# A change to a kernel

A Trainium2 kernel in Tile. Each change is traced through the code before it is run; then its result is given, and at the end why.

## The inputs

From the reference program:

~~~python
D_MODEL = 2048
BATCH = 1
SEQ = 256
DEPTH = 1
GRID_W = 64
HEAD_DIM = 128
NA_HEADS = 4
NA_WIN_R = 8
NA_WIN_C = 16
DA_HEADS = 4
DA_QK_DIM = 64
DA_V_DIM = 2 * DA_QK_DIM
DA_BLOCK = 128
GDN_HEADS = 8
GDN_DK = 128
GDN_DV = 128
GDN_CONV = 5
GDN_CHUNK = 64
N_BRANCHES = 3
FFN_HIDDEN = (((8 * D_MODEL + 2) // 3 + 255) // 256) * 256
RMS_EPS = 1e-6
NA_W = NA_HEADS * HEAD_DIM
DA_QK_W = DA_HEADS * 2 * DA_QK_DIM
DA_V_W = DA_HEADS * DA_V_DIM
GDN_K_W = GDN_HEADS * GDN_DK
GDN_V_W = GDN_HEADS * GDN_DV
GDN_CONV_CH = 2 * GDN_K_W + GDN_V_W
IN_SIZES = (NA_W, NA_W, NA_W, DA_QK_W, DA_QK_W, DA_V_W, GDN_K_W, GDN_K_W, GDN_V_W, GDN_V_W, 2 * GDN_HEADS, 2 * GDN_HEADS)
IN_WIDTH = sum(IN_SIZES)
kernel_name = "hybrid_natten_diffattn_gdn_block"
_drawn_inputs = setup_inputs
def setup_inputs(seed: int = 0) -> dict:
    key = jax.random.key(seed)
    ks = jax.random.split(key, 32)
    f32 = jnp.float32
    L, D = DEPTH, D_MODEL
    def nrm(k, shape, scale):
        return jax.random.normal(k, shape, f32) * scale
    dt = jnp.exp(jax.random.uniform(ks[18], (L, 2, GDN_HEADS), f32, math.log(1e-3), math.log(1e-1)))
    return {
        "x": nrm(ks[0], (BATCH, SEQ, D), 1.0),
        "c": nrm(ks[1], (BATCH, D), 1.0),
        "ada_w": nrm(ks[2], (L, D, 6 * D), 0.5 * D ** -0.5),
        "ada_b": nrm(ks[3], (L, 6 * D), 0.02),
        "norm1_g": 1.0 + nrm(ks[4], (L, D), 0.02),
        "norm2_g": 1.0 + nrm(ks[5], (L, D), 0.02),
        "w_in": nrm(ks[6], (L, D, IN_WIDTH), D ** -0.5),
        "gate_w": nrm(ks[7], (L, D, N_BRANCHES * D), D ** -0.5),
        "gate_b": nrm(ks[8], (L, N_BRANCHES * D), 0.1),
        "na_qnorm_g": 1.0 + nrm(ks[9], (L, HEAD_DIM), 0.02),
        "na_knorm_g": 1.0 + nrm(ks[10], (L, HEAD_DIM), 0.02),
        "na_rpb": nrm(ks[11], (L, NA_HEADS, 2 * NA_WIN_R - 1, 2 * NA_WIN_C - 1), 0.1),
        "da_qnorm_g": 1.0 + nrm(ks[12], (L, DA_QK_DIM), 0.02),
        "da_knorm_g": 1.0 + nrm(ks[13], (L, DA_QK_DIM), 0.02),
        "da_lambda": nrm(ks[14], (L, 4, DA_QK_DIM), 0.1),
        "da_subln_g": 1.0 + nrm(ks[15], (L, DA_V_DIM), 0.02),
        "gdn_conv_w": nrm(ks[16], (L, GDN_CONV, GDN_CONV_CH), GDN_CONV ** -0.5),
        "gdn_a_log": jnp.log(jax.random.uniform(ks[17], (L, 2, GDN_HEADS), f32, 1.0, 16.0)),
        "gdn_dt_bias": dt + jnp.log(-jnp.expm1(-dt)),
        "gdn_norm_g": 1.0 + nrm(ks[19], (L, GDN_DV), 0.02),
        "w_branch_a": nrm(ks[20], (L, NA_W, D), NA_W ** -0.5),
        "w_branch_b": nrm(ks[21], (L, DA_V_W, D), DA_V_W ** -0.5),
        "w_branch_c": nrm(ks[22], (L, GDN_V_W, D), GDN_V_W ** -0.5),
        "w_out": nrm(ks[23], (L, D, D), D ** -0.5),
        "ffn_w1": nrm(ks[24], (L, D, FFN_HIDDEN), D ** -0.5),
        "ffn_w3": nrm(ks[25], (L, D, FFN_HIDDEN), D ** -0.5),
        "ffn_w2": nrm(ks[26], (L, FFN_HIDDEN, D), FFN_HIDDEN ** -0.5),
    }
def setup_inputs(seed=0):
    import zlib
    import numpy as np
    out = dict(_drawn_inputs(seed))
    spreads = {}
    factors = {'norm1_g': 8.0,
     'norm2_g': 8.0,
     'gate_b': 8.0,
     'na_qnorm_g': 8.0,
     'na_knorm_g': 8.0,
     'na_rpb': 8.0,
     'da_qnorm_g': 8.0,
     'da_knorm_g': 8.0,
     'da_lambda': 5.346,
     'da_subln_g': 8.0,
     'gdn_norm_g': 8.0}
    for name, (base, spread) in spreads.items():
        noise = np.random.default_rng([zlib.crc32(name.encode()), seed]).standard_normal(out[name].shape)
        drawn = base * np.exp(spread * noise) if base else spread * noise
        out[name] = jnp.asarray(drawn.astype(out[name].dtype))
    for name, factor in factors.items():
        out[name] = (out[name] * factor).astype(out[name].dtype)
    return out
~~~

## The kernel

This version passes the check below. Parts that the changes do not touch are left out, as marked.

~~~python
import numpy as np
import concourse.bass as bass
from concourse import mybir
F32 = mybir.dt.float32
F32R = mybir.dt.float32r
AF = mybir.ActivationFunctionType
ALU = mybir.AluOpType
AX = mybir.AxisListType
PSUM = bass.MemoryType.PSUM
P = 128
T = 256
D = 2048
KT = 16
EPS = 1e-6
LAM_INIT = 0.2
SLICES = [2, 3, 4, 7]
SET_LNEXP = "natural_log_exp_and_others"
SET_SILU = "silu_and_others"
SET_SIGM = "sigmoid_and_others"
WIN_ORDER = ["c%d" % i for i in range(24)] + ["ba"] + ["z%d" % i for i in range(8)] \
    + ["n%d" % i for i in range(12)] + ["d%d" % i for i in range(12)]
V_ADAB, V_G1, V_G2, V_GB, V_CW, V_C = 0, 96, 112, 128, 176, 296
V_NAQ, V_NAK, V_DAQ, V_DAK, V_SUB, V_GN, V_ALOG, V_DTB = range(312, 320)
V_N = 320
C_ID, C_ONE, C_MEAN, C_BLK, C_TRIF, C_TRIB, C_XOR, C_RAMP = 0, 128, 256, 384, 512, 640, 768, 768 + 7 * 128
C_N = C_RAMP + 384
def slice_tiles():
    k0, res = 0, []
    for n in SLICES:
        res.append(list(range(k0, k0 + n)))
        k0 += n
    return res
def stream_plan():
    groups = []
    for s, ks in enumerate(slice_tiles()):
        for n in range(len(WIN_ORDER)):
            groups.append((("in", s, n), [("win", k, n) for k in ks]))
    for n in range(16):
# ... lines 39 to 56 left out
def ada_plan():
    res = []
    for ks in slice_tiles():
        cols = [k for k in ks] + [16 + k for k in ks]
        res.append((cols, max(1, 16 // len(cols))))
    for sec in (2, 3, 4, 5):
        for j in range(4):
            res.append(([16 * sec + 4 * j + i for i in range(4)], 4))
    return res
def hybrid_kernel(tc, xT, wst, ada, vec, cst, nab, lamv, out):
    nc = tc.nc
    from contextlib import ExitStack
    es = ExitStack()
    pool = lambda name, bufs, **k: es.enter_context(tc.tile_pool(name=name, bufs=bufs, **k))
    one = pool("one", 1)
    rawp = pool("raw", 3)
    whl = pool("whl", 3)
    pgp = pool("pg", 35)
    hpp = pool("hp", 3)
    ps = pool("ps", 4, space=PSUM)
    uid = [0]
    def nm(s):
        uid[0] += 1
        return "%s_%d" % (s, uid[0])
    def page(name, dt=F32):
        return pgp.tile([P, 1024], dt, tag="pg", name=nm(name))
    def half(name, dt=F32):
        return hpp.tile([P, 512], dt, tag="hp", name=nm(name))
    def psd():
        return ps.tile([P, 512], F32, tag="sd", name=nm("sd"))
    def pmm():
        return ps.tile([P, 512], F32, tag="mm", name=nm("mm"))
    def small(name, w):
        return one.tile([P, w], F32, name=nm(name))
    mm, act, V = nc.tensor.matmul, nc.scalar.activation, nc.vector
    tt, stt, ts = V.tensor_tensor, V.scalar_tensor_tensor, V.tensor_scalar
    nosync = mybir.DependencyInfo(mybir.DependencyClass.NoSync, mybir.DependencyReason.DATA)
    phase = {"gate": None, "ins": []}
    def special(i):
        if phase["gate"] is not None:
            tc.add_manual_dep(i.ins, phase["gate"].ins.name, nosync, reason="table phase")
        phase["ins"].append(i)
        return i
    def new_phase(name):
        g = nc.scalar.preload_act_table_set(name)
        for i in phase["ins"]:
            tc.add_manual_dep(g.ins, i.ins.name, nosync, reason="table phase")
        if phase["gate"] is not None:
            tc.add_manual_dep(g.ins, phase["gate"].ins.name, nosync, reason="table phase")
        phase["gate"], phase["ins"] = g, []
    def sact(*a, **k):
        return special(act(*a, **k))
    vt = small("vec", V_N)
    nc.scalar.dma_start(vt, vec)
    ct = small("cst", C_N)
    nc.scalar.dma_start(ct, cst)
    lamt = small("lam", 256)
    nc.scalar.dma_start(lamt, lamv)
    IDN, ONE, MEAN = ct[:, C_ID:C_ID + P], ct[:, C_ONE:C_ONE + P], ct[:, C_MEAN:C_MEAN + P]
    BLK, TRIF, TRIB = ct[:, C_BLK:C_BLK + P], ct[:, C_TRIF:C_TRIF + P], ct[:, C_TRIB:C_TRIB + P]
    eps = small("eps", 1)
    V.memset(eps, EPS)
    def col(i):
        return vt[:, i:i + 1]
    xpg = []
    for j in range(4):
        t = page("x")
        nc.sync.dma_start(t, xT[j])
        xpg.append(t)
    def tile_of(pages, k):
        return pages[k // 4][:, (k % 4) * T:(k % 4 + 1) * T]
    sc = small("sc", 16)
# ... lines 129 to 132 left out
    for cols, r in aplan:
        aoff.append(aoff[-1] + len(cols) * P * D)
    acc = {}
    def ada_units(gi):
        cols, r = aplan[gi]
        n = len(cols)
        nt = -(-16 // r)
        hf = -(-n // 2) if n * P > 1024 else n
        def unit(u):
            k0 = u * r
            rr = min(r, 16 - k0)
            raw = rawp.tile([P, 2048], F32, tag="raw", name=nm("araw"))
            o = aoff[gi] + k0 * P * n * P
            src = ada[o:o + P * rr * n * P].rearrange("(p f) -> p f", p=P)
            nc.sync.dma_start(raw[:, :rr * n * P], src)
            if u == 0:
                acc[gi] = [page("acc") for _ in range(-(-n // hf))]
            for kk in range(rr):
                k = k0 + kk
                for a, c0 in zip(acc[gi], range(0, n, hf)):
                    w = (min(n, c0 + hf) - c0) * P
                    src = raw[:, (kk * n + c0) * P:(kk * n + c0) * P + w]
                    if k == 0:
                        ts(a[:, :w], src, sc[:, 0:1], None, op0=ALU.mult)
                    else:
                        stt(a[:, :w], src, sc[:, k:k + 1], a[:, :w], op0=ALU.mult, op1=ALU.add)
            if u == nt - 1:
                pt = psd()
                for i in range(n):
                    a = acc[gi][i // hf]
                    mm(pt[:, i:i + 1], a[:, (i % hf) * P:(i % hf + 1) * P], ONE[:, 0:1], start=True, stop=True)
                i = 0
                while i < n:
                    j = i
                    while j + 1 < n and cols[j + 1] == cols[j] + 1:
                        j += 1
                    c = cols[i]
                    w = j - i + 1
                    tt(mod[:, c:c + w], pt[:, i:j + 1], vt[:, V_ADAB + c:V_ADAB + c + w], op=ALU.add)
                    i = j + 1
                del acc[gi]
        return [lambda u=u: unit(u) for u in range(nt)]
    for u in ada_units(0):
        u()
    new_phase(SET_LNEXP)
    rstd = small("rstd", T)
    def finish_rms(pt, dst):
        v = half("v")
        ts(v[:, :T], pt[:, :T], 1.0 / 16, EPS, op0=ALU.mult, op1=ALU.add)
        sact(dst, pt[:, :T], AF.Ln, bias=eps, scale=1.0 / 16)
        sact(dst, dst, AF.Exp, scale=-0.5)
        tt(v[:, T:], dst, dst, op=ALU.mult)
        stt(v[:, T:], v[:, T:], -0.5, v[:, :T], op0=ALU.mult, op1=ALU.mult)
        stt(dst, v[:, T:], 1.5, dst, op0=ALU.add, op1=ALU.mult)
    pt = psd()
    for j in range(4):
        sq = page("sq")
        act(sq, xpg[j], AF.Square)
        for i in range(4):
            mm(pt[:, :T], MEAN, sq[:, i * T:(i + 1) * T], start=(j + i == 0), stop=(j == 3 and i == 3))
    finish_rms(pt, rstd)
    G = small("G", 32)
    def make_h(hh, hl, pages, ks, r, sh, scl, g, goff):
        k0, w = ks[0], len(ks)
        stt(G[:, goff + k0:goff + k0 + w], mod[:, scl + k0:scl + k0 + w], 1.0,
            vt[:, g + k0:g + k0 + w], op0=ALU.add, op1=ALU.mult)
        for k in ks:
            t = half("ht")
            s = mod[:, sh + k:sh + k + 1]
            stt(t[:, :T], tile_of(pages, k), G[:, goff + k:goff + k + 1], r, op0=ALU.mult, op1=ALU.mult)
            hi = tile_of(hh, k)
            act(hi, t[:, :T], AF.Identity, bias=s)
            stt(tile_of(hl, k), t[:, :T], s, hi.bitcast(F32), op0=ALU.add, op1=ALU.subtract)
    def split(hi, lo, src):
        nc.scalar.copy(hi, src)
        tt(lo, src, hi.bitcast(F32), op=ALU.subtract)
    hh = [page("hh", F32R) for _ in range(4)]
    hl = [page("hl", F32R) for _ in range(4)]
    make_h(hh, hl, xpg, slice_tiles()[0], rstd, 0, 16, V_G1, 0)
    U = {}
    def upage(key):
        if key not in U:
            U[key] = page("u" + key)
        return U[key]
    def u_of(n):
        name = WIN_ORDER[n]
        if name == "ba":
            if "ba" not in U:
                U["ba"] = half("ba")
            return U["ba"][:, :T]
        i = int(name[1:])
        return upage(name[0] + str(i // 4))[:, (i % 4) * T:(i % 4 + 1) * T]
    ydict = {}
    def rms_page(u, lhs, g, mul=None, scale=1.0):
        sq = page("sq")
        act(sq, u, AF.Square)
        r = page("r")
        yield
        for j in range(2):
            pt = psd()
            mm(pt, lhs, sq[:, j * 512:(j + 1) * 512], start=True, stop=True)
            sact(r[:, j * 512:(j + 1) * 512], pt, AF.Ln, bias=eps)
        yield
        for j in range(2):
            s = slice(j * 512, (j + 1) * 512)
            sact(r[:, s], r[:, s], AF.Exp, scale=-0.5)
            stt(u[:, s], u[:, s], g, r[:, s], op0=ALU.mult, op1=ALU.mult)
            yield
    def to_tokens(u, dst, n=4):
        for j in range(2):
            pt = psd()
            for i in range(4):
                b = j * 4 + i
                nc.tensor.transpose(pt[:, i * P:(i + 1) * P], u[:, b * P:(b + 1) * P], IDN)
            nc.scalar.copy(dst[:, j * 512:(j + 1) * 512], pt)
            yield
    def transpose_p(p):
        pt = psd()
        for kt in range(2):
            for qt in range(2):
                nc.tensor.transpose(pt[:, kt * T + qt * P:kt * T + (qt + 1) * P],
                                    p[:, qt * T + kt * P:qt * T + (kt + 1) * P], IDN)
        r = half("pT")
        nc.scalar.copy(r, pt)
        return r
    def na_side():
        bias = [page("nab") for _ in range(2)]
        for j in range(2):
            nc.gpsimd.dma_start(bias[j], nab[j])
        q, k, v = U["n0"], U["n1"], U["n2"]
        yield from rms_page(q, MEAN, col(V_NAQ))
        yield from rms_page(k, MEAN, col(V_NAK))
        vt_ = page("vtok")
        yield from to_tokens(v, vt_)
        yh, yl = page("yah", F32R), page("yal", F32R)
        ydict["a"] = (yh, yl)
        st = small("nast", 32)
        for h in range(4):
            pt = psd()
            for qt in range(2):
                mm(pt[:, qt * T:(qt + 1) * T], q[:, h * T + qt * P:h * T + (qt + 1) * P],
                   k[:, h * T:(h + 1) * T], start=True, stop=True)
            s = half("s")
            stt(s, pt, float(P) ** -0.5, bias[h // 2][:, (h % 2) * 512:(h % 2 + 1) * 512], op0=ALU.mult, op1=ALU.add)
            yield
            m, z = st[:, h * 8:h * 8 + 2], st[:, h * 8 + 2:h * 8 + 4]
            V.tensor_reduce(m, s[:].rearrange("p (a b) -> p a b", a=2), AX.X, ALU.max, negate=True)
            for qt in range(2):
                w = slice(qt * T, (qt + 1) * T)
                sact(s[:, w], s[:, w], AF.Exp, bias=m[:, qt:qt + 1], accum_out=z[:, qt:qt + 1])
            yield
            V.reciprocal(z, z)
            for qt in range(2):
                w = slice(qt * T, (qt + 1) * T)
                ts(s[:, w], s[:, w], z[:, qt:qt + 1], None, op0=ALU.mult)
            pT = transpose_p(s)
            yield
            po = psd()
            for kt in range(2):
                mm(po[:, :T], vt_[:, (h * 2 + kt) * P:(h * 2 + kt + 1) * P], pT[:, kt * T:(kt + 1) * T],
                   start=(kt == 0), stop=(kt == 1))
            split(yh[:, h * T:(h + 1) * T], yl[:, h * T:(h + 1) * T], po[:, :T])
            yield
    def lam_side():
        lt = small("lt", 132)
        for j in range(2):
            tt(lt[:, j * 64:(j + 1) * 64], lamt[:, j * 128:j * 128 + 64], lamt[:, j * 128 + 64:j * 128 + 128], op=ALU.mult)
        V.tensor_reduce(lt[:, 128:130], lt[:, 0:128].rearrange("p (a b) -> p a b", a=2), AX.X, ALU.add)
        sact(lt[:, 128:130], lt[:, 128:130], AF.Exp)
        stt(lt[:, 130:131], lt[:, 128:129], LAM_INIT, lt[:, 129:130], op0=ALU.add, op1=ALU.subtract)
        ts(lt[:, 131:132], col(V_SUB), 1.0 - LAM_INIT, None, op0=ALU.mult)
        ydict["lam"] = lt[:, 130:131]
        ydict["sub"] = lt[:, 131:132]
    def da_side():
        q, k, v = U["d0"], U["d1"], U["d2"]
        lam_side()
        g8 = small("g8", 1)
        ts(g8, col(V_DAQ), 0.125, None, op0=ALU.mult)
        yield from rms_page(q, BLK, g8)
        yield from rms_page(k, BLK, col(V_DAK))
        vt_ = page("vtok")
        yield from to_tokens(v, vt_)
        yh, yl = page("ybh", F32R), page("ybl", F32R)
        ydict["b"] = (yh, yl)
        st = small("dast", 64)
        o = page("o")
        c0 = ct[:]
        ramp = bass.AP(c0.tensor, c0.offset + C_RAMP, [list(c0.ap[0]), [P, 2], [1, T]])
        for h in range(4):
            a = half("a")
            maps, zs = [], []
            for m in range(2):
                pt = psd()
                for qt in range(2):
                    mm(pt[:, (1 - qt) * T:(2 - qt) * T], q[m * 64:(m + 1) * 64, h * T + qt * P:h * T + (qt + 1) * P],
                       k[m * 64:(m + 1) * 64, h * T:(h + 1) * T], start=True, stop=True)
                s = half("s")
                s3, p3 = s[:].rearrange("p (a b) -> p a b", a=2), pt[:].rearrange("p (a b) -> p a b", a=2)
                stt(s3, ramp, -(2.0 ** (-2 * (h + 1))), p3, op0=ALU.mult, op1=ALU.add)
                yield
                b0 = h * 16 + m * 8
                mx, z = st[:, b0:b0 + 2], st[:, b0 + 2:b0 + 4]
                V.tensor_reduce(mx, s3, AX.X, ALU.max, negate=True)
                for j in range(2):
                    w = slice(j * T, (j + 1) * T)
                    sact(s[:, w], s[:, w], AF.Exp, bias=mx[:, j:j + 1], accum_out=z[:, j:j + 1])
                yield
                V.reciprocal(z, z)
                maps.append(s)
                zs.append(z)
            tt(zs[1], zs[1], ydict["lam"].broadcast_to([P, 2]), op=ALU.mult)
            for j in range(2):
                w = slice(j * T, (j + 1) * T)
                ts(maps[1][:, w], maps[1][:, w], zs[1][:, j:j + 1], None, op0=ALU.mult)
                stt(a[:, (1 - j) * T:(2 - j) * T], maps[0][:, w], zs[0][:, j:j + 1], maps[1][:, w],
                    op0=ALU.mult, op1=ALU.subtract)
            yield
            pT = transpose_p(a)
            yield
            po = psd()
            for kt in range(2):
                mm(po[:, :T], vt_[:, (h * 2 + kt) * P:(h * 2 + kt + 1) * P], pT[:, kt * T:(kt + 1) * T],
                   start=(kt == 0), stop=(kt == 1))
            nc.scalar.copy(o[:, h * T:(h + 1) * T], po[:, :T])
            yield
        yield from rms_page(o, MEAN, ydict["sub"])
        for j in range(2):
            s = slice(j * 512, (j + 1) * 512)
            split(yh[:, s], yl[:, s], o[:, s])
            yield
    def conv_side(page_i):
        u = U["c%d" % page_i]
        for i in range(4):
            t = page_i * 4 + i
            src = u[:, i * T:(i + 1) * T]
            a = half("cv")
            ts(a[:, :T], src, col(V_CW + t * 5 + 2), None, op0=ALU.mult)
            for tap in (0, 1, 3, 4):
                d = tap - 2
                lo, hi = max(0, -d), T - max(0, d)
                stt(a[:, lo:hi], src[:, lo + d:hi + d], col(V_CW + t * 5 + tap), a[:, lo:hi], op0=ALU.mult, op1=ALU.add)
            sact(src, a[:, :T], AF.Silu)
            yield
    def z_side():
        for j in range(2):
            u = U["z%d" % j]
            for s in (slice(0, 512), slice(512, 1024)):
                sact(u[:, s], u[:, s], AF.Silu)
            yield
    gd = {}
    def bcast(colap, n):
        return colap.unsqueeze(2).broadcast_to([P, n, P])
    def three(t, n=4):
        return t.rearrange("p (h n) -> p h n", h=n)
    def gdn_small():
        ba = U["ba"]
        x = half("gx")
        gb = half("gb")
        V.memset(gb[:, :T], 0.0)
        b, al, w = ba[0:16, :T], ba[32:48, :T], x[0:16, :T]
        sact(w, b, AF.Exp, scale=-1.0)
        ts(w, w, 1.0, None, op0=ALU.add)
        V.reciprocal(gb[0:16, :T], w)
        xa, xb = x[32:48, :T], x[32:48, T:]
        ts(al, al, vt[32:48, V_DTB:V_DTB + 1], None, op0=ALU.add)
        act(xa, al, AF.Abs)
        sact(xa, xa, AF.Exp, scale=-1.0)
        sact(xa, xa, AF.Ln, bias=1.0)
        stt(xb, al, 0.0, xa, op0=ALU.max, op1=ALU.add)
        ea = small("ea", 1)
        sact(ea[32:48, :], vt[32:48, V_ALOG:V_ALOG + 1], AF.Exp)
        ts(gb[32:48, :T], xb, ea[32:48, :], -1.0, op0=ALU.mult, op1=ALU.mult)
        yield
        gt = small("gt", 96)
        pt = psd()
        for c in range(2):
            nc.tensor.transpose(pt[:, c * P:(c + 1) * P], gb[:, c * P:(c + 1) * P], IDN)
        V.tensor_copy(gt[:].rearrange("p (c n) -> p c n", c=2), pt[:, :T].rearrange("p (c n) -> p c n", c=2)[:, :, 0:48])
        yield
        pt = psd()
        for c in range(2):
            g0 = c * 48 + 32
            mm(pt[:, c * 32:c * 32 + 8], TRIF, gt[:, g0:g0 + 8], start=True, stop=True)
            mm(pt[:, c * 32 + 8:c * 32 + 16], TRIB, gt[:, g0 + 8:g0 + 16], start=True, stop=True)
            mm(pt[:, c * 32 + 16:c * 32 + 32], ONE, gt[:, g0:g0 + 16], start=True, stop=True)
        gc = small("gc", 64)
        V.tensor_copy(gc, pt[:, :64])
        g3 = gc[:].rearrange("p (c n) -> p c n", c=2)
        beg, ekt = small("beg", 32), small("ekt", 32)
        b3, e3 = beg[:].rearrange("p (c n) -> p c n", c=2), ekt[:].rearrange("p (c n) -> p c n", c=2)
        sact(b3, g3[:, :, 0:16], AF.Exp)
        tt(b3, b3, gt[:].rearrange("p (c n) -> p c n", c=2)[:, :, 0:16], op=ALU.mult)
        tt(e3, g3[:, :, 16:32], g3[:, :, 0:16], op=ALU.subtract)
        sact(ekt, ekt, AF.Exp)
        gd.update(gt=gt, gc=gc, beg=beg, ekt=ekt)
        yield
    def gdn_norms(hg):
        yield from rms_page(U["c%d" % hg], ONE, float(P) ** -0.5)
        yield from rms_page(U["c%d" % (2 + hg)], ONE, 1.0)
    def gdn_decay(hg, c):
        gt, gc = gd["gt"], gd["gc"]
# ... lines 434 to 452 left out
        tt(d2, d1, tb, op=ALU.min)
        tt(d1, d1, tb, op=ALU.max)
        sact(d2, d2, AF.Exp)
        sact(d1, d1, AF.Exp, scale=-1.0)
# ... lines 457 to 459 left out
    def gdn_prep(hg, c):
        gt = gd["gt"]
# ... lines 462 to 472 left out
        def blk(t, i):
            return t[:, i * T + c * P:i * T + (c + 1) * P]
# ... lines 475 to 480 left out
        A = d1
        tt(A, d1, pk, op=ALU.mult)
        tt(A, A, bm, op=ALU.mult)
        gd[("A", hg, c)] = A
        kq = page("kq")
        tt(d2, d2, pq, op=ALU.mult)
# ... lines 487 to 489 left out
        yield
    def sel(t, b, i=None):
        a = t[:]
        n, off = (256 // b, a.offset) if i is None else (64 // b, a.offset + i * P)
        return bass.AP(a.tensor, off, [list(a.ap[0]), [2 * b, n], [512 + b, 2], [1, b]])
    def nat(t, b):
        return t.rearrange("p (n f b) -> p n f b", f=2, b=b)
    def gdn_inverse(hg, c):
        A = gd.pop(("A", hg, c))
        X, Y = page("X"), page("Y")
        ib = IDN.unsqueeze(1).broadcast_to([P, 8, P])
        nc.gpsimd.tensor_copy(three(X[:], 8), ib)
        nc.gpsimd.tensor_copy(three(Y[:], 8), ib)
        yield
        for l in range(7):
            b = 1 << l
            msk = ct[:, C_XOR + l * P:C_XOR + (l + 1) * P].unsqueeze(1).broadcast_to([P, 4, P])
            q = half("q")
            if l == 0:
                nc.gpsimd.tensor_tensor(three(q[:]), three(A), msk, op=ALU.mult)
                r = psd()
                for i in range(4):
                    nc.tensor.transpose(r[:, i * P:(i + 1) * P], q[:, i * P:(i + 1) * P], IDN)
                nc.gpsimd.tensor_tensor(sel(X, b), sel(X, b), nat(q[:], b), op=ALU.subtract)
                tt(sel(Y, b), sel(Y, b), nat(r[:], b), op=ALU.subtract)
# ... lines 515 to 536 left out
        gt = gd["gt"]
# ... lines 538 to 540 left out
        def blk(t, i):
            return t[:, i * T + c * P:i * T + (c + 1) * P]
# ... lines 543 to 559 left out
        Y, vb, kk = gd.pop(("Y", hg, c)), gd.pop(("vb", hg, c)), gd.pop(("kk", hg, c))
# ... lines 561 to 569 left out
        pt = psd()
# ... lines 571 to 574 left out
        pt = psd()
# ... lines 576 to 608 left out
    def gdn_final(hg):
        o = gd.pop(("o", hg))
        yield from rms_page(o, MEAN, col(V_GN))
        yh, yl = page("ych", F32R), page("ycl", F32R)
        z = U["z%d" % hg]
        for s in (slice(0, 512), slice(512, 1024)):
            tt(o[:, s], o[:, s], z[:, s], op=ALU.mult)
            split(yh[:, s], yl[:, s], o[:, s])
            yield
        ydict["c%d" % hg] = (yh, yl)
    def both(a, b):
        while a or b:
            if a and next(a, "end") == "end":
                a = None
            yield
            if b and next(b, "end") == "end":
                b = None
            yield
    def gdn_early():
        for hg in range(2):
            yield from gdn_norms(hg)
        for hg in range(2):
            for c in range(2):
                yield from gdn_decay(hg, c)
# ... lines 633 to 645 left out
    side = []
    def run_side(n):
        while n > 0 and side:
            if next(side[0], "end") == "end":
                side.pop(0)
            else:
                n -= 1
    def flush():
        while side:
            run_side(1 << 30)
    plan = stream_plan()
    tiles = []
    for gi, (key, tl) in enumerate(plan):
# ... lines 659 to 662 left out
    def load(ch):
        if ch in raws or ch >= nhalf // 2:
            return
        t = rawp.tile([P, 2048], F32, tag="raw", name=nm("raw"))
        nc.sync.dma_start(t, wst[ch])
        raws[ch] = t
    def conv(hx):
        if hx in convs or hx >= nhalf:
            return
        load(hx // 2)
        src = raws[hx // 2][:, (hx % 2) * 1024:(hx % 2 + 1) * 1024]
        a = whl.tile([P, 1024], F32R, tag="wh", name=nm("wh"))
        b = whl.tile([P, 1024], F32R, tag="wl", name=nm("wl"))
        split(a, b, src)
        convs[hx] = (a, b)
    gstate = {}
    pages = {}
    x2 = []
    def operands(key):
        t = key[0]
        if t in ("in", "ga", "gb", "gc"):
            return hh, hl
        if t == "pa":
            return [ydict["a"][0]], [ydict["a"][1]]
        if t == "pb":
            return [ydict["b"][0]], [ydict["b"][1]]
        if t == "pc":
            return [ydict["c0"][0], ydict["c1"][0]], [ydict["c0"][1], ydict["c1"][1]]
        if t == "out":
            return pages["mh"], pages["ml"]
        if t in ("f1", "f3"):
            return pages["h2h"], pages["h2l"]
        return pages["hidh"], pages["hidl"]
    def gate_page(name, n):
        l = pages.setdefault(name, [])
        if n // 4 == len(l):
            l.append(page(name))
        return tile_of(l, n)
    def rpage(name, n):
        l = pages.setdefault(name, [])
        if n // 4 == len(l):
            l.append(page(name, F32R))
        return tile_of(l, n)
    def evac(key, pt):
        t, n = key[0], key[-1]
        p = pt[:, :T]
        if t == "in":
            u = u_of(n)
            if key[1] == 0:
                nc.scalar.copy(u, p)
            else:
                tt(u, u, p, op=ALU.add)
        elif t == "ga":
            act(gate_page("ga", n), p, AF.Identity, bias=col(V_GB + n))
        elif t == "gb":
            pages["gb"] = half("gb")
            sact(pages["gb"][:, :T], p, AF.Sigmoid, bias=col(V_GB + 16 + n))
        elif t == "gc":
            sact(gate_page("gc", n), p, AF.Sigmoid, bias=col(V_GB + 32 + n))
        elif t == "pa":
            m = tile_of(pages["ga"], n)
            tt(m, m, p, op=ALU.mult)
        elif t == "pb":
            g, m = pages["gb"], tile_of(pages["ga"], n)
            tt(g[:, T:], g[:, :T], p, op=ALU.mult)
            tt(m, m, g[:, T:], op=ALU.add)
        elif t == "pc":
            g, m = tile_of(pages["gc"], n), tile_of(pages["ga"], n)
            tt(g, g, p, op=ALU.mult)
            tt(m, m, g, op=ALU.add)
            split(rpage("mh", n), rpage("ml", n), m)
        elif t == "out":
            x1 = tile_of(x2, n)
            stt(x1, p, mod[:, 32 + n:33 + n], x1, op0=ALU.mult, op1=ALU.add)
            sq = half("sq2")
            act(sq[:, :T], x1, AF.Square)
            if n == 0:
                pages["ss"] = psd()
            mm(pages["ss"][:, :T], MEAN, sq[:, :T], start=(n == 0), stop=(n == 15))
        elif t == "f1":
            s = half("sl")
            sact(s[:, :T], p, AF.Silu)
            pages["sl"] = s
        elif t == "f3":
            s = pages["sl"]
            tt(s[:, T:], s[:, :T], p, op=ALU.mult)
            split(rpage("hidh", n), rpage("hidl", n), s[:, T:])
        elif t == "f2":
            x1 = tile_of(x2, n)
            stt(x1, p, mod[:, 80 + n:81 + n], x1, op0=ALU.mult, op1=ALU.add)
            nc.scalar.dma_start(out[n], x1)
    def before(key):
        t, n = key[0], key[-1]
        if t == "in" and n == 0 and key[1] > 0:
            make_h(hh, hl, xpg, slice_tiles()[key[1]], rstd, 0, 16, V_G1, 0)
        if t == "in" and key[1] == 3 and n == 0:
            new_phase(SET_SILU)
        if t == "ga" and n == 0:
            xpg.clear()
        if t == "pa" and n == 0:
            flush()
            new_phase(SET_SIGM)
            for pgt in pages["ga"]:
                sact(pgt, pgt, AF.Sigmoid)
            side.append(gdn_main())
        if t == "pc" and n == 0:
            flush()
            for j in range(4):
                tl = page("x")
                nc.gpsimd.dma_start(tl, xT[j])
                x2.append(tl)
        if t == "f1" and n == 0:
            finish_rms(pages["ss"], rstd)
            pages["h2h"] = [page("h2h", F32R) for _ in range(4)]
            pages["h2l"] = [page("h2l", F32R) for _ in range(4)]
            new_phase(SET_SILU)
            make_h(pages["h2h"], pages["h2l"], x2, list(range(16)), rstd, 48, 64, V_G2, 16)
    def after(key):
        t, n = key[0], key[-1]
        if t == "in" and key[1] == 3:
            name = WIN_ORDER[n]
            if name[0] == "c" and int(name[1:]) % 4 == 3:
                side.append(conv_side(int(name[1:]) // 4))
            elif name == "z7":
                side.append(z_side())
            elif name == "n0":
                flush()
                new_phase(SET_LNEXP)
                side.append(gdn_small())
            elif name == "n11":
                side.append(na_side())
            elif name == "d11":
                side.append(da_side())
                side.append(gdn_early())
    first = {}
    for i, (gi, _, _) in enumerate(tiles):
        first.setdefault(plan[gi][0], i // 16)
    hooks = {}
    def spread(units, c0, c1):
        for i, u in enumerate(units):
            hooks.setdefault(c0 + i * (c1 - c0) // len(units), []).append(u)
    for s in range(1, 4):
        c0, c1 = first[("in", s - 1, 0)], first[("in", s, 0)]
        spread(ada_units(s), c0, c0 + max(1, (c1 - c0) * 9 // 10))
    rest = [u for g in range(4, 16) for u in ada_units(g)]
    spread(rest, first[("pa", 0)], first[("out", 12)])
    rest = [u for g in range(16, 20) for u in ada_units(g)]
    spread(rest, first[("f1", 2)], first[("f2", 0)])
    LA = 2
# ... lines 812 to 818 left out
        wh, wl = convs.pop(hx)
# ... lines 820 to 839 left out
def pack(inputs):
    f = {k: np.asarray(v) for k, v in inputs.items()}
    f32 = np.float32
    r = {}
    r["xT"] = np.ascontiguousarray(
        f["x"][0].T.reshape(4, 4, P, T).transpose(0, 2, 1, 3).reshape(4, P, 1024))
    win = f["w_in"][0]
    o = np.cumsum([0, 512, 512, 512, 512, 512, 512, 1024, 1024, 1024, 1024, 16, 16])
    ba = np.zeros((D, P), f32)
    ba[:, 0:16] = win[:, o[10]:o[11]]
    ba[:, 32:48] = win[:, o[11]:o[12]]
    cols = np.concatenate([win[:, o[6]:o[9]], ba, win[:, o[9]:o[10]], win[:, :o[6]]], axis=1)
    ws = {"win": cols, "gate": f["gate_w"][0], "wa": f["w_branch_a"][0], "wb": f["w_branch_b"][0],
          "wc": f["w_branch_c"][0], "wout": f["w_out"][0], "w1": f["ffn_w1"][0], "w3": f["ffn_w3"][0],
          "w2": f["ffn_w2"][0]}
    tl = [t for _, g in stream_plan() for t in g]
    wst = np.empty((len(tl) // 16, P, 16, P), f32)
    for i, (w, k, n) in enumerate(tl):
        wst[i // 16, :, i % 16, :] = ws[w][k * P:(k + 1) * P, n * P:(n + 1) * P]
    r["wst"] = wst.reshape(len(tl) // 16, P, 2048)
    aw = f["ada_w"][0].reshape(16, P, 96, P)
    parts = []
# ... lines 862 to 875 left out
    vec[:, V_DAQ] = np.tile(f["da_qnorm_g"][0], 2)
    vec[:, V_DAK] = np.tile(f["da_knorm_g"][0], 2)
# ... lines 878 to 881 left out
    r["vec"] = vec
    i = np.arange(P)
    cst = np.zeros((P, C_N), f32)
    cst[:, C_ID:C_ID + P] = np.eye(P)
    cst[:, C_ONE:C_ONE + P] = 1.0
    cst[:, C_MEAN:C_MEAN + P] = 1.0 / P
    cst[:, C_BLK:C_BLK + P] = (i[:, None] // 64 == i[None] // 64) / 64.0
    cst[:, C_TRIF:C_TRIF + P] = i[:, None] <= i[None]
    cst[:, C_TRIB:C_TRIB + P] = i[:, None] >= i[None]
    for l in range(7):
        cst[:, C_XOR + l * P:C_XOR + (l + 1) * P] = ((i[:, None] >> l) ^ (i[None] >> l)) == 1
    cst[:, C_RAMP:C_RAMP + 384] = np.abs(i[:, None] + 128 - np.arange(384)[None])
    r["cst"] = cst
    tok = np.arange(T)
    row, cl = tok // 64, tok % 64
    st = np.clip(cl - 8, 0, 48)
    dr = row[None] - row[:, None] + 7
    dc = cl[None] - cl[:, None]
# ... lines 900 to 905 left out
_NAMES = ["xT", "wst", "ada", "vec", "cst", "nab", "lamv"]
def kernel(**inputs):
# ... lines 908 to 912 left out
    args = [nc.dram_tensor(n, arrays[n].shape, F32, kind="ExternalInput").ap() for n in _NAMES]
    args.append(nc.dram_tensor("out", (16, P, T), F32, kind="ExternalOutput").ap())
# ... lines 915 to 920 left out
~~~

## The check

Each version is built for the chip and then run in the instruction-level simulator with its race detector on. The run must end, and the outputs must be finite and agree with the reference within bounds. A version can fail by a data race, a semaphore race, a deadlock, NaN or inf, wrong values, a read of memory that it has not written, or a refusal by the build. The simulator fills memory that was never written with NaN and refuses most reads of bytes that still belong to an earlier tile. Tile gives a tile its slot at its first write; tiles of one tag take their slots in the order in which the code first writes them, while other ready work may be reordered; a deadlock over slots is found when the kernel is built.

## Change 1, to the kernel above

~~~diff
--- before.py
+++ after.py
@@ -14,15 +14,17 @@
 EPS = 1e-6
 LAM_INIT = 0.2
 SLICES = [2, 3, 4, 7]
+NPAGE, NHALF = 33, 4
 SET_LNEXP = "natural_log_exp_and_others"
 SET_SILU = "silu_and_others"
 SET_SIGM = "sigmoid_and_others"
-WIN_ORDER = ["c%d" % i for i in range(24)] + ["ba"] + ["z%d" % i for i in range(8)] \
-    + ["n%d" % i for i in range(12)] + ["d%d" % i for i in range(12)]
+WIN_ORDER = ["ba"] + ["z%d" % i for i in range(8)]
+for _i in range(12):
+    WIN_ORDER += ["c%d" % (2 * _i), "n%d" % _i, "c%d" % (2 * _i + 1), "d%d" % _i]
 V_ADAB, V_G1, V_G2, V_GB, V_CW, V_C = 0, 96, 112, 128, 176, 296
 V_NAQ, V_NAK, V_DAQ, V_DAK, V_SUB, V_GN, V_ALOG, V_DTB = range(312, 320)
 V_N = 320
-C_ID, C_ONE, C_MEAN, C_BLK, C_TRIF, C_TRIB, C_XOR, C_RAMP = 0, 128, 256, 384, 512, 640, 768, 768 + 7 * 128
+C_ID, C_BLK, C_TRIF, C_TRIB, C_XOR, C_RAMP = 0, 128, 256, 384, 512, 512 + 7 * 128
 C_N = C_RAMP + 384
 def slice_tiles():
     k0, res = 0, []
@@ -71,23 +73,28 @@
     one = pool("one", 1)
     rawp = pool("raw", 3)
     whl = pool("whl", 3)
-    pgp = pool("pg", 35)
-    hpp = pool("hp", 3)
+    mtp = pool("mt", 3)
+    pgp = pool("pg", NPAGE)
     ps = pool("ps", 4, space=PSUM)
+    side_es = ExitStack()
+    sdp = side_es.enter_context(tc.tile_pool(name="sdp", bufs=1))
+    hpp = side_es.enter_context(tc.tile_pool(name="hp", bufs=NHALF))
     uid = [0]
     def nm(s):
         uid[0] += 1
         return "%s_%d" % (s, uid[0])
-    def page(name, dt=F32):
-        return pgp.tile([P, 1024], dt, tag="pg", name=nm(name))
+    def page(name, dt=F32, p=None):
+        return (p or pgp).tile([P, 1024], dt, tag="pg", name=nm(name))
     def half(name, dt=F32):
         return hpp.tile([P, 512], dt, tag="hp", name=nm(name))
+    def quarter(name):
+        return mtp.tile([P, T], F32, tag="mt", name=nm(name))
     def psd():
         return ps.tile([P, 512], F32, tag="sd", name=nm("sd"))
     def pmm():
         return ps.tile([P, 512], F32, tag="mm", name=nm("mm"))
-    def small(name, w):
-        return one.tile([P, w], F32, name=nm(name))
+    def small(name, w, p=None):
+        return (p or one).tile([P, w], F32, name=nm(name))
     mm, act, V = nc.tensor.matmul, nc.scalar.activation, nc.vector
     tt, stt, ts = V.tensor_tensor, V.scalar_tensor_tensor, V.tensor_scalar
     nosync = mybir.DependencyInfo(mybir.DependencyClass.NoSync, mybir.DependencyReason.DATA)
@@ -108,11 +115,13 @@
         return special(act(*a, **k))
     vt = small("vec", V_N)
     nc.scalar.dma_start(vt, vec)
-    ct = small("cst", C_N)
-    nc.scalar.dma_start(ct, cst)
-    lamt = small("lam", 256)
-    nc.scalar.dma_start(lamt, lamv)
-    IDN, ONE, MEAN = ct[:, C_ID:C_ID + P], ct[:, C_ONE:C_ONE + P], ct[:, C_MEAN:C_MEAN + P]
+    om = small("om", 2 * P)
+    ONE, MEAN = om[:, :P], om[:, P:]
+    V.memset(MEAN, 1.0 / P)
+    V.memset(ONE, 1.0)
+    ct = small("cst", C_N, sdp)
+    lamt = small("lam", 256, sdp)
+    IDN = ct[:, C_ID:C_ID + P]
     BLK, TRIF, TRIB = ct[:, C_BLK:C_BLK + P], ct[:, C_TRIF:C_TRIF + P], ct[:, C_TRIB:C_TRIB + P]
     eps = small("eps", 1)
     V.memset(eps, EPS)
@@ -147,20 +156,25 @@
             nc.sync.dma_start(raw[:, :rr * n * P], src)
             if u == 0:
                 acc[gi] = [page("acc") for _ in range(-(-n // hf))]
+                if gi == 0:
+                    acc[gi] = [acc[gi][0][:, :512], acc[gi][0][:, 512:]]
             for kk in range(rr):
                 k = k0 + kk
-                for a, c0 in zip(acc[gi], range(0, n, hf)):
+                for j, c0 in enumerate(range(0, n, hf)):
+                    a = acc[gi][k % 2 if gi == 0 else j]
                     w = (min(n, c0 + hf) - c0) * P
                     src = raw[:, (kk * n + c0) * P:(kk * n + c0) * P + w]
-                    if k == 0:
-                        ts(a[:, :w], src, sc[:, 0:1], None, op0=ALU.mult)
+                    if k == 0 or (gi == 0 and k == 1):
+                        ts(a[:, :w], src, sc[:, k:k + 1], None, op0=ALU.mult)
                     else:
                         stt(a[:, :w], src, sc[:, k:k + 1], a[:, :w], op0=ALU.mult, op1=ALU.add)
             if u == nt - 1:
                 pt = psd()
                 for i in range(n):
-                    a = acc[gi][i // hf]
-                    mm(pt[:, i:i + 1], a[:, (i % hf) * P:(i % hf + 1) * P], ONE[:, 0:1], start=True, stop=True)
+                    l = acc[gi] if gi == 0 else [acc[gi][i // hf]]
+                    for j, a in enumerate(l):
+                        mm(pt[:, i:i + 1], a[:, (i % hf) * P:(i % hf + 1) * P], ONE[:, 0:1],
+                           start=(j == 0), stop=(j == len(l) - 1))
                 i = 0
                 while i < n:
                     j = i
@@ -172,18 +186,16 @@
                     i = j + 1
                 del acc[gi]
         return [lambda u=u: unit(u) for u in range(nt)]
-    for u in ada_units(0):
-        u()
     new_phase(SET_LNEXP)
     rstd = small("rstd", T)
     def finish_rms(pt, dst):
-        v = half("v")
-        ts(v[:, :T], pt[:, :T], 1.0 / 16, EPS, op0=ALU.mult, op1=ALU.add)
+        v, y = quarter("v"), quarter("y")
+        ts(v, pt[:, :T], 1.0 / 16, EPS, op0=ALU.mult, op1=ALU.add)
         sact(dst, pt[:, :T], AF.Ln, bias=eps, scale=1.0 / 16)
         sact(dst, dst, AF.Exp, scale=-0.5)
-        tt(v[:, T:], dst, dst, op=ALU.mult)
-        stt(v[:, T:], v[:, T:], -0.5, v[:, :T], op0=ALU.mult, op1=ALU.mult)
-        stt(dst, v[:, T:], 1.5, dst, op0=ALU.add, op1=ALU.mult)
+        tt(y, dst, dst, op=ALU.mult)
+        stt(y, y, -0.5, v, op0=ALU.mult, op1=ALU.mult)
+        stt(dst, y, 1.5, dst, op0=ALU.add, op1=ALU.mult)
     pt = psd()
     for j in range(4):
         sq = page("sq")
@@ -191,18 +203,22 @@
         for i in range(4):
             mm(pt[:, :T], MEAN, sq[:, i * T:(i + 1) * T], start=(j + i == 0), stop=(j == 3 and i == 3))
     finish_rms(pt, rstd)
+    for u in ada_units(0):
+        u()
+    nc.scalar.dma_start(ct, cst)
+    nc.scalar.dma_start(lamt, lamv)
     G = small("G", 32)
     def make_h(hh, hl, pages, ks, r, sh, scl, g, goff):
         k0, w = ks[0], len(ks)
         stt(G[:, goff + k0:goff + k0 + w], mod[:, scl + k0:scl + k0 + w], 1.0,
             vt[:, g + k0:g + k0 + w], op0=ALU.add, op1=ALU.mult)
         for k in ks:
-            t = half("ht")
+            t = quarter("ht")
             s = mod[:, sh + k:sh + k + 1]
-            stt(t[:, :T], tile_of(pages, k), G[:, goff + k:goff + k + 1], r, op0=ALU.mult, op1=ALU.mult)
+            stt(t, tile_of(pages, k), G[:, goff + k:goff + k + 1], r, op0=ALU.mult, op1=ALU.mult)
             hi = tile_of(hh, k)
-            act(hi, t[:, :T], AF.Identity, bias=s)
-            stt(tile_of(hl, k), t[:, :T], s, hi.bitcast(F32), op0=ALU.add, op1=ALU.subtract)
+            act(hi, t, AF.Identity, bias=s)
+            stt(tile_of(hl, k), t, s, hi.bitcast(F32), op0=ALU.add, op1=ALU.subtract)
     def split(hi, lo, src):
         nc.scalar.copy(hi, src)
         tt(lo, src, hi.bitcast(F32), op=ALU.subtract)
@@ -218,12 +234,12 @@
         name = WIN_ORDER[n]
         if name == "ba":
             if "ba" not in U:
-                U["ba"] = half("ba")
-            return U["ba"][:, :T]
+                U["ba"] = small("ba", T, sdp)
+            return U["ba"]
         i = int(name[1:])
         return upage(name[0] + str(i // 4))[:, (i % 4) * T:(i % 4 + 1) * T]
     ydict = {}
-    def rms_page(u, lhs, g, mul=None, scale=1.0):
+    def rms_page(u, lhs, g, newton=False):
         sq = page("sq")
         act(sq, u, AF.Square)
         r = page("r")
@@ -231,11 +247,18 @@
         for j in range(2):
             pt = psd()
             mm(pt, lhs, sq[:, j * 512:(j + 1) * 512], start=True, stop=True)
-            sact(r[:, j * 512:(j + 1) * 512], pt, AF.Ln, bias=eps)
+            s = slice(j * 512, (j + 1) * 512)
+            if newton:
+                ts(sq[:, s], pt, EPS, None, op0=ALU.add)
+            sact(r[:, s], pt, AF.Ln, bias=eps)
         yield
         for j in range(2):
             s = slice(j * 512, (j + 1) * 512)
             sact(r[:, s], r[:, s], AF.Exp, scale=-0.5)
+            if newton:
+                tt(sq[:, s], sq[:, s], r[:, s], op=ALU.mult)
+                stt(sq[:, s], sq[:, s], -0.5, r[:, s], op0=ALU.mult, op1=ALU.mult)
+                stt(r[:, s], sq[:, s], 1.5, r[:, s], op0=ALU.add, op1=ALU.mult)
             stt(u[:, s], u[:, s], g, r[:, s], op0=ALU.mult, op1=ALU.mult)
             yield
     def to_tokens(u, dst, n=4):
@@ -258,15 +281,15 @@
     def na_side():
         bias = [page("nab") for _ in range(2)]
         for j in range(2):
-            nc.gpsimd.dma_start(bias[j], nab[j])
+            nc.sync.dma_start(bias[j], nab[j])
         q, k, v = U["n0"], U["n1"], U["n2"]
-        yield from rms_page(q, MEAN, col(V_NAQ))
-        yield from rms_page(k, MEAN, col(V_NAK))
+        yield from rms_page(q, MEAN, col(V_NAQ), True)
+        yield from rms_page(k, MEAN, col(V_NAK), True)
         vt_ = page("vtok")
         yield from to_tokens(v, vt_)
         yh, yl = page("yah", F32R), page("yal", F32R)
         ydict["a"] = (yh, yl)
-        st = small("nast", 32)
+        st = small("nast", 32, sdp)
         for h in range(4):
             pt = psd()
             for qt in range(2):
@@ -294,7 +317,7 @@
             split(yh[:, h * T:(h + 1) * T], yl[:, h * T:(h + 1) * T], po[:, :T])
             yield
     def lam_side():
-        lt = small("lt", 132)
+        lt = small("lt", 132, sdp)
         for j in range(2):
             tt(lt[:, j * 64:(j + 1) * 64], lamt[:, j * 128:j * 128 + 64], lamt[:, j * 128 + 64:j * 128 + 128], op=ALU.mult)
         V.tensor_reduce(lt[:, 128:130], lt[:, 0:128].rearrange("p (a b) -> p a b", a=2), AX.X, ALU.add)
@@ -306,15 +329,15 @@
     def da_side():
         q, k, v = U["d0"], U["d1"], U["d2"]
         lam_side()
-        g8 = small("g8", 1)
+        g8 = small("g8", 1, sdp)
         ts(g8, col(V_DAQ), 0.125, None, op0=ALU.mult)
-        yield from rms_page(q, BLK, g8)
-        yield from rms_page(k, BLK, col(V_DAK))
+        yield from rms_page(q, BLK, g8, True)
+        yield from rms_page(k, BLK, col(V_DAK), True)
         vt_ = page("vtok")
         yield from to_tokens(v, vt_)
         yh, yl = page("ybh", F32R), page("ybl", F32R)
         ydict["b"] = (yh, yl)
-        st = small("dast", 64)
+        st = small("dast", 64, sdp)
         o = page("o")
         c0 = ct[:]
         ramp = bass.AP(c0.tensor, c0.offset + C_RAMP, [list(c0.ap[0]), [P, 2], [1, T]])
@@ -399,11 +422,11 @@
         sact(xa, xa, AF.Exp, scale=-1.0)
         sact(xa, xa, AF.Ln, bias=1.0)
         stt(xb, al, 0.0, xa, op0=ALU.max, op1=ALU.add)
-        ea = small("ea", 1)
+        ea = small("ea", 1, sdp)
         sact(ea[32:48, :], vt[32:48, V_ALOG:V_ALOG + 1], AF.Exp)
         ts(gb[32:48, :T], xb, ea[32:48, :], -1.0, op0=ALU.mult, op1=ALU.mult)
         yield
-        gt = small("gt", 96)
+        gt = small("gt", 96, sdp)
         pt = psd()
         for c in range(2):
             nc.tensor.transpose(pt[:, c * P:(c + 1) * P], gb[:, c * P:(c + 1) * P], IDN)
@@ -415,10 +438,10 @@
             mm(pt[:, c * 32:c * 32 + 8], TRIF, gt[:, g0:g0 + 8], start=True, stop=True)
             mm(pt[:, c * 32 + 8:c * 32 + 16], TRIB, gt[:, g0 + 8:g0 + 16], start=True, stop=True)
             mm(pt[:, c * 32 + 16:c * 32 + 32], ONE, gt[:, g0:g0 + 16], start=True, stop=True)
-        gc = small("gc", 64)
+        gc = small("gc", 64, sdp)
         V.tensor_copy(gc, pt[:, :64])
         g3 = gc[:].rearrange("p (c n) -> p c n", c=2)
-        beg, ekt = small("beg", 32), small("ekt", 32)
+        beg, ekt = small("beg", 32, sdp), small("ekt", 32, sdp)
         b3, e3 = beg[:].rearrange("p (c n) -> p c n", c=2), ekt[:].rearrange("p (c n) -> p c n", c=2)
         sact(b3, g3[:, :, 0:16], AF.Exp)
         tt(b3, b3, gt[:].rearrange("p (c n) -> p c n", c=2)[:, :, 0:16], op=ALU.mult)
@@ -498,8 +521,8 @@
         A = gd.pop(("A", hg, c))
         X, Y = page("X"), page("Y")
         ib = IDN.unsqueeze(1).broadcast_to([P, 8, P])
-        nc.gpsimd.tensor_copy(three(X[:], 8), ib)
-        nc.gpsimd.tensor_copy(three(Y[:], 8), ib)
+        nc.scalar.copy(three(X[:], 8), ib)
+        nc.scalar.copy(three(Y[:], 8), ib)
         yield
         for l in range(7):
             b = 1 << l
@@ -676,6 +699,7 @@
         split(a, b, src)
         convs[hx] = (a, b)
     gstate = {}
+    late = []
     pages = {}
     x2 = []
     def operands(key):
@@ -715,8 +739,8 @@
         elif t == "ga":
             act(gate_page("ga", n), p, AF.Identity, bias=col(V_GB + n))
         elif t == "gb":
-            pages["gb"] = half("gb")
-            sact(pages["gb"][:, :T], p, AF.Sigmoid, bias=col(V_GB + 16 + n))
+            pages["gb"] = quarter("gb")
+            sact(pages["gb"], p, AF.Sigmoid, bias=col(V_GB + 16 + n))
         elif t == "gc":
             sact(gate_page("gc", n), p, AF.Sigmoid, bias=col(V_GB + 32 + n))
         elif t == "pa":
@@ -724,8 +748,8 @@
             tt(m, m, p, op=ALU.mult)
         elif t == "pb":
             g, m = pages["gb"], tile_of(pages["ga"], n)
-            tt(g[:, T:], g[:, :T], p, op=ALU.mult)
-            tt(m, m, g[:, T:], op=ALU.add)
+            tt(g, g, p, op=ALU.mult)
+            tt(m, m, g, op=ALU.add)
         elif t == "pc":
             g, m = tile_of(pages["gc"], n), tile_of(pages["ga"], n)
             tt(g, g, p, op=ALU.mult)
@@ -734,19 +758,19 @@
         elif t == "out":
             x1 = tile_of(x2, n)
             stt(x1, p, mod[:, 32 + n:33 + n], x1, op0=ALU.mult, op1=ALU.add)
-            sq = half("sq2")
-            act(sq[:, :T], x1, AF.Square)
+            sq = quarter("sq2")
+            act(sq, x1, AF.Square)
             if n == 0:
                 pages["ss"] = psd()
-            mm(pages["ss"][:, :T], MEAN, sq[:, :T], start=(n == 0), stop=(n == 15))
+            mm(pages["ss"][:, :T], MEAN, sq, start=(n == 0), stop=(n == 15))
         elif t == "f1":
-            s = half("sl")
-            sact(s[:, :T], p, AF.Silu)
+            s = quarter("sl")
+            sact(s, p, AF.Silu)
             pages["sl"] = s
         elif t == "f3":
             s = pages["sl"]
-            tt(s[:, T:], s[:, :T], p, op=ALU.mult)
-            split(rpage("hidh", n), rpage("hidl", n), s[:, T:])
+            tt(s, s, p, op=ALU.mult)
+            split(rpage("hidh", n), rpage("hidl", n), s)
         elif t == "f2":
             x1 = tile_of(x2, n)
             stt(x1, p, mod[:, 80 + n:81 + n], x1, op0=ALU.mult, op1=ALU.add)
@@ -769,11 +793,14 @@
             flush()
             for j in range(4):
                 tl = page("x")
-                nc.gpsimd.dma_start(tl, xT[j])
+                nc.sync.dma_start(tl, xT[j])
                 x2.append(tl)
+        if t == "out" and n == 0:
+            side_es.close()
+            late.append(pool("late", 4))
         if t == "f1" and n == 0:
             finish_rms(pages["ss"], rstd)
-            pages["h2h"] = [page("h2h", F32R) for _ in range(4)]
+            pages["h2h"] = [page("h2h", F32R, late[0]) for _ in range(4)]
             pages["h2l"] = [page("h2l", F32R) for _ in range(4)]
             new_phase(SET_SILU)
             make_h(pages["h2h"], pages["h2l"], x2, list(range(16)), rstd, 48, 64, V_G2, 16)
@@ -785,15 +812,10 @@
                 side.append(conv_side(int(name[1:]) // 4))
             elif name == "z7":
                 side.append(z_side())
-            elif name == "n0":
+            elif name == "d11":
                 flush()
                 new_phase(SET_LNEXP)
-                side.append(gdn_small())
-            elif name == "n11":
-                side.append(na_side())
-            elif name == "d11":
-                side.append(da_side())
-                side.append(gdn_early())
+                side.extend([na_side(), gdn_small(), da_side(), gdn_early()])
     first = {}
     for i, (gi, _, _) in enumerate(tiles):
         first.setdefault(plan[gi][0], i // 16)
@@ -848,7 +870,9 @@
     ba = np.zeros((D, P), f32)
     ba[:, 0:16] = win[:, o[10]:o[11]]
     ba[:, 32:48] = win[:, o[11]:o[12]]
-    cols = np.concatenate([win[:, o[6]:o[9]], ba, win[:, o[9]:o[10]], win[:, :o[6]]], axis=1)
+    part = {"c": win[:, o[6]:o[9]], "z": win[:, o[9]:o[10]], "n": win[:, :o[3]], "d": win[:, o[3]:o[6]]}
+    cols = np.concatenate([ba if n == "ba" else part[n[0]][:, int(n[1:]) * P:(int(n[1:]) + 1) * P]
+                           for n in WIN_ORDER], axis=1)
     ws = {"win": cols, "gate": f["gate_w"][0], "wa": f["w_branch_a"][0], "wb": f["w_branch_b"][0],
           "wc": f["w_branch_c"][0], "wout": f["w_out"][0], "w1": f["ffn_w1"][0], "w3": f["ffn_w3"][0],
           "w2": f["ffn_w2"][0]}
@@ -883,8 +907,6 @@
     i = np.arange(P)
     cst = np.zeros((P, C_N), f32)
     cst[:, C_ID:C_ID + P] = np.eye(P)
-    cst[:, C_ONE:C_ONE + P] = 1.0
-    cst[:, C_MEAN:C_MEAN + P] = 1.0 / P
     cst[:, C_BLK:C_BLK + P] = (i[:, None] // 64 == i[None] // 64) / 64.0
     cst[:, C_TRIF:C_TRIF + P] = i[:, None] <= i[None]
     cst[:, C_TRIB:C_TRIB + P] = i[:, None] >= i[None]
~~~

### Trace

1. Hunks in order.
 - `WIN_ORDER` is reordered; constants `C_ONE` and `C_MEAN` go, the other offsets shift.
 - Pools: new `mt` (3 × 1 KiB), `pg` 35→33, `hp` 3→4, and `sdp` and `hp` under `side_es`. `page` and `small` take a pool; `quarter` is new.
 - `om` is memset; `ct` and `lamt` live in `sdp`, with their DMAs after `ada_units(0)`.
 - Ada group 0 uses two half-page accumulators and two matmuls per column.
 - `finish_rms` and `make_h` use quarters; `rms_page` gains a Newton step; `ba` and the side smalls move to `sdp`.
 - `nab` and the second `xT` load go to the sync queue; the `X`/`Y` copies go to ScalarE.
 - `gb`, `sq2`, `sl` become quarters. `side_es.close()` and `late` come at `out` 0, with `h2h` in `late`.
 - The side order changes after `d11`. `pack` builds columns by name and drops the two constants.

2. Column order. The count is 1+8+12·4 = 57; before it was 24+1+8+24 = 57. `part["n"]` is `win[:, :1536]`, 12 tiles; `"d"` is 1536:3072, 12 tiles; `"c"` is 3072 wide, 24 tiles; `"z"` is 1024, 8 tiles. First trip: n=0 is `ba`. Middle: n=9 is `c0`, n=10 `n0`, n=12 `d0`. Last: n=56 is `d11`. `u_of` uses the same names, so each column lands on its own page.

3. Does a side job read a page too early? In slice 3, `c3` queues `conv_side(0)` after c0..c3; `c23` (n=55) queues the sixth; `z7` queues `z_side`. At `d11`, `flush()` ends all Silu work, then `new_phase(SET_LNEXP)`. `na_side`, `gdn_small`, `da_side` and `gdn_early` follow, and all their U tiles are complete. `gdn_small` fills `gd` before `gdn_early` reads it.

4. Constants. Offsets are 0,128,256,384,512 and ramp at 512+896=1408; `C_N` = 1792. `pack` writes with the same names. `MEAN` is first used in the x-square matmuls, where `om` was memset earlier. `ONE[:, 0:1]` is used in `ada_units(0)`, also after it. `IDN`, `BLK`, `TRIF` and the ramp are read only in side work, after `dma_start(ct, cst)`.

5. Ada group 0. It has `cols` = [0,1,16,17], n=4, r=4, nt=4, hf=4, w=512. One page is split at 512. k=0 writes half 0 and k=1 writes half 1 by `ts`; k=2 adds to half 0; k=15 adds to half 1. In PSUM, column i gets start at j=0 and adds at j=1. The Trainium skill's PSUM page says a first matmul clears the bank's bits, not its data. Column i is finished before column i+1 starts, so nothing partial is lost. For other groups the list has one element and the index `j` matches the old zip.

6. Newton step. `sq[:, s]` becomes v=mean+eps after the matmul read that half; the second matmul reads only the other half. Then v·r, times −0.5·r, plus 1.5, times r gives r(1.5−0.5vr²), with `r` written by Exp first. ScalarE and VectorE both read `pt`; same-bank pairs are serialised by the framework. The dropped `mul` and `scale` arguments have no printed caller.

7. Quarters, three slots. `finish_rms` holds `v` and `y`. `make_h` holds one at a time. `gb` is one value overwritten per n, written by Sigmoid and used in place at `pb`. `sl` lives from `f1` to `f3`. `sq2` dies at its matmul. At most two live: closes. In-place `tt(s, s, p)` is elementwise at the same address. `y` is first written by `tt(y, dst, dst)`.

8. Halves, four slots. In `da_side`: s for m=0, s for m=1, then `a`, then `pT` after both s are dead, so at most 3. `gdn_small` holds `gx` and `gb`. `ba` no longer occupies a slot, so capacity rises from 2 to 4 while it lives. The old three sufficed for the left-out gdn code.

9. Pages, 33 slots. Late slice 3: xpg 4, hh/hl 8, U 14, acc 2 = 28. `na_side` with ga full: 14+8+4 = 26, plus nab 2, plus sq and r = 30; later vtok, yah, yal with n2 dead is also 30. `da_side` peaks near 28: U 11, hh/hl 8, ga 4, a-pair 2, less d2, plus vtok, ybh, ybl, o. At `pc`: ga 4, gc 4, x2 4, mh/ml 8, c-pairs 4, acc 1 = 25. FFN: 5632/128 = 44 tiles, so hidh 11, hidl 11, x2 4, h2l 4, acc 1 = 31; the old count with h2h was 35, exactly the old pool. Entering `gdn_early`: c 6, z 2, hh/hl 8, ga 3, y pairs 4 = 23, leaving 10. The retained pages of `gdn_decay` and `gdn_prep` are partly left out, so that peak cannot be formed; it remains a risk.

10. Space, bytes. `one`: 1280+1024+32+64+384 (assuming a 96-wide `mod`)+1024+128 = 3936. raw 24576, whl 24576, mt 3072, pg 135168: subtotal 191328. `sdp`: 7168+1024+1024+128+544+32+256+32+384+256+128+128 = 11104. `hp` 8192. Total 210624, below about 208 KiB (about 212,800). The old layout by the same sum is 14016+49152+143360+6144 = 212672, so unseen smalls are at most a couple of hundred bytes. It fits. After closing, 191328+16384 = 207712 fits too.

11. Does anything touch `sdp` or `hp` after closing? Side work is flushed at `pc` 0. `out`, `f1`, `f3`, `f2` use quarters, `om`, `eps`, `mod`, `rstd`, `vt`, all in surviving pools. Ada units running up to `out` 12 use raw, pg, PSUM and `ONE`. `sdp` and `hp` are the last SBUF pools opened, so closing pops the top, and `hp` goes before `sdp`. `late` tiles reuse those bytes; the framework tracks earlier users, and the last readers all precede `out` 0 in program order without depending on `late`.

12. Engines. ScalarE may read a broadcast SBUF view and write SBUF. Plain DMAs from sync are legal. Does a page wait on sync block a needed load? At `nab` 26 or fewer pages are live, at `x2` under 25 before its four, so their slots come free through earlier work whose loads precede them.

13. `special` ordering: `finish_rms` at `f1` 0 uses Ln and Exp while the SIGM phase gate stands, as in the passing form; the preload is only a hint beside the table load the Trainium skill's ScalarE page says is put before activations that need one. The change alters no set membership there.

14. Weighing. No printed line gives a fault. The riskiest new access is `h2h` in `late` over the bytes of `ct` and the halves; `flush()` at `pc` 0 and the move to quarters close it. What remains open is the gdn page peak against 33 slots, which could only show as a build deadlock. The forecast is a pass.

Verdict before the run: it passes the check (chance of passing: 79 in 100).

### Result

The version passed the check.

## Why change 1 passed

A near version deadlocked:

~~~text
DeadlockException: Deadlock detected!
Tile h2h_1641_11271 (needed by I-11313, InstActivation from kernel.py::220) is waiting for a slot of tag 'pg' of pool 'late' (bufs=4); all of that tag's slots are held by h2h_1639_11269, h2h_1640_11270, h2l_1643_11273, h2l_1644_11274.
Tile ht_1658_11323 (needed by I-11324, InstTensorScalarPtr from kernel.py::218) is waiting for a slot of tag 'mt' of pool 'mt' (bufs=3); all of that tag's slots are held by ht_1655_11311, ht_1656_11315, ht_1657_11319.
[cut]
~~~

From that version to this one:

~~~diff
--- before.py
+++ after.py
@@ -15,5 +15,5 @@
 LAM_INIT = 0.2
 SLICES = [2, 3, 4, 7]
-NPAGE, NHALF, NLATE = 33, 4, 4
+NPAGE, NHALF = 33, 4
 SET_LNEXP = "natural_log_exp_and_others"
 SET_SILU = "silu_and_others"
@@ -75,5 +75,5 @@
     whl = pool("whl", 3)
     mtp = pool("mt", 3)
-    pgp = [pool("pg", NPAGE)]
+    pgp = pool("pg", NPAGE)
     ps = pool("ps", 4, space=PSUM)
     side_es = ExitStack()
@@ -84,6 +84,6 @@
         uid[0] += 1
         return "%s_%d" % (s, uid[0])
-    def page(name, dt=F32):
-        return pgp[-1].tile([P, 1024], dt, tag="pg", name=nm(name))
+    def page(name, dt=F32, p=None):
+        return (p or pgp).tile([P, 1024], dt, tag="pg", name=nm(name))
     def half(name, dt=F32):
         return hpp.tile([P, 512], dt, tag="hp", name=nm(name))
@@ -798,9 +798,8 @@
         if t == "out" and n == 0:
             side_es.close()
-            late.append(tc.tile_pool(name="late", bufs=NLATE))
-            pgp.append(es.enter_context(late[0]))
+            late.append(pool("late", 4))
         if t == "f1" and n == 0:
             finish_rms(pages["ss"], rstd)
-            pages["h2h"] = [page("h2h", F32R) for _ in range(4)]
+            pages["h2h"] = [page("h2h", F32R, late[0]) for _ in range(4)]
             pages["h2l"] = [page("h2l", F32R) for _ in range(4)]
             new_phase(SET_SILU)
~~~

The riskiest place is the RMS output before the FFN. `pages["h2h"]` asks for `page("h2h", F32R, late[0])`, four pages from a pool with four slots, while `pages["h2l"]` keeps the default `pgp`. With `hidh` 11, `hidl` 11, `x2` 4, `h2l` 4 and one ada accumulator page, `pgp` holds 31 of 33.

The near version pushed the late pool onto the `pgp` list, so `pgp[-1]` served every later page, `h2l` included. `make_h` first writes pages pairwise: `h2h` and `h2l` page 0 at k=0, page 1 at k=4. That fills four slots. At k=8 the third `h2h` page needs a fifth. This matches the message: `h2h_1641_11271` waits while `h2h_1639_11269`, `h2h_1640_11270`, `h2l_1643_11273` and `h2l_1644_11274` hold the pool. The FFN matmuls that read those pages also need the unwritten k tiles, so likely nothing releases them. The `mt` wait of `ht_1658_11323` likely follows from it: the three `ht` holders' users are stuck behind it.

The check states the deciding rule, that a tile takes its slot at its first write; the message names the four tiles that still hold the slots. Tile found the deadlock while building, so no program existed. Sending only `h2h` to `late` prevents it.

On a chip. No chip run of this version is shown, and a pass in the simulator leaves that open.

The trace in hindsight. The forecast was right. Step 9 decided it, placing `h2l` but not `h2h` in the page pool, with step 10 pricing `late` at 16384 bytes; neither says outright that four `h2h` pages meet four slots, nor walks the order of first writes in `make_h`. False in step 9: "Late slice 3 ... acc 2 = 28". The units of group 3 are spread from the start of slice 2 to 90% of the way to slice 3, so no accumulator is live there, and `make_h` reads `xpg` for the last time at the start of slice 3, so its four pages are free too: 22. Step 13's "the preload is only a hint" is a guess. Steps 8 and 9 leaned on left-out gdn lines; the pass settles the open page peak against 33 slots and the four halves, for the build and simulator.

To carry over. When a change moves some tiles of one tag to a new pool, list every later tile that draws from it and count, in first-write order, those still awaiting a reader against its slots.
